# A change to a kernel

A Trainium2 kernel in Tile. Each change is traced through the code before it is run; then its result is given, and at the end why.

## The inputs

From the reference program:

~~~python
D_MODEL = 1024
BATCH = 1
SEQ = 256
DEPTH = 2
DEC_BATCH = 1
DEC_SEQ = 1024
PAST_LEN = 512
GRID_W = 64
N_REC = (DEPTH + 1) // 2
N_ATT = DEPTH // 2
POOL_WIDTH = D_MODEL // 2
POOL_WINDOWS = (2, 4, 8, 16)
POOL_GROUPS = len(POOL_WINDOWS)
POOL_GROUP_DIM = POOL_WIDTH // POOL_GROUPS
REC_WIDTH = D_MODEL // 2
REC_HEAD_DIM = 128
REC_HEADS = REC_WIDTH // REC_HEAD_DIM
CHUNK = 16
REC_IN_WIDTH = 2 * POOL_WIDTH + 5 * REC_WIDTH
REC_OUT_IN = POOL_WIDTH + REC_WIDTH
ATT_HEAD_DIM = 128
ATT_HEADS = D_MODEL // ATT_HEAD_DIM
ATT_KV_HEADS = 2
ATT_WIDTH = ATT_HEADS * ATT_HEAD_DIM
KV_WIDTH = ATT_KV_HEADS * ATT_HEAD_DIM
ATT_IN_WIDTH = 2 * ATT_WIDTH + 2 * KV_WIDTH
AXIS_DIM = ATT_HEAD_DIM // 2
Q_BLOCK = 128
ROPE_THETA = 10000.0
EPS = 1e-6
F_MIN = 1e-6
kernel_name = "hybrid_pool_hgrn2_gqa_prefix_diffusion_step"
_drawn_inputs = setup_inputs
def setup_inputs(seed: int = 0) -> dict:
    key = jax.random.key(seed)
    ks = jax.random.split(key, 21)
    f32 = jnp.float32
    def nrm(k, shape, scale):
        return jax.random.normal(k, shape, f32) * scale
    D = D_MODEL
    return {
        "x_prompt": nrm(ks[0], (BATCH, SEQ, D), 1.0),
        "x_sample": nrm(ks[1], (DEC_BATCH, DEC_SEQ, D), 1.0),
        "c": nrm(ks[2], (DEC_BATCH, D), 1.0),
        "state_hgrn": nrm(ks[3], (DEC_BATCH, N_REC, 2, REC_HEADS, REC_HEAD_DIM, REC_HEAD_DIM), 0.5),
        "cache_k": nrm(ks[4], (DEC_BATCH, N_ATT, PAST_LEN, ATT_KV_HEADS, ATT_HEAD_DIM), 1.0),
        "cache_v": nrm(ks[5], (DEC_BATCH, N_ATT, PAST_LEN, ATT_KV_HEADS, ATT_HEAD_DIM), 1.0),
        "c_ctx": nrm(ks[6], (D,), 1.0),
        "ada_w": nrm(ks[7], (DEPTH, D, 3 * D), 0.5 * D ** -0.5),
        "ada_b": nrm(ks[8], (DEPTH, 3 * D), 0.02),
        "norm_pre": 1.0 + nrm(ks[9], (DEPTH, D), 0.05),
        "norm_post": 1.0 + nrm(ks[10], (DEPTH, D), 0.05),
        "rec_w_in": nrm(ks[11], (N_REC, D, REC_IN_WIDTH), D ** -0.5),
        "rec_lb_logits": nrm(ks[12], (N_REC, 2, REC_WIDTH), 0.1),
        "rec_head_norm": 1.0 + nrm(ks[13], (N_REC, REC_HEAD_DIM), 0.05),
        "pool_w": nrm(ks[14], (N_REC, POOL_GROUPS, POOL_GROUP_DIM, POOL_GROUP_DIM), POOL_GROUP_DIM ** -0.5),
        "pool_scale": 1.0 + nrm(ks[15], (N_REC, POOL_WIDTH), 0.05),
        "rec_w_out": nrm(ks[16], (N_REC, REC_OUT_IN, D), REC_OUT_IN ** -0.5),
        "att_w_in": nrm(ks[17], (N_ATT, D, ATT_IN_WIDTH), D ** -0.5),
        "att_q_norm": 1.0 + nrm(ks[18], (N_ATT, ATT_HEAD_DIM), 0.05),
        "att_k_norm": 1.0 + nrm(ks[19], (N_ATT, ATT_HEAD_DIM), 0.05),
        "att_w_out": nrm(ks[20], (N_ATT, ATT_WIDTH, D), ATT_WIDTH ** -0.5),
    }
def setup_inputs(seed=0):
    import zlib
    import numpy as np
    out = dict(_drawn_inputs(seed))
    spreads = {}
    factors = {'state_hgrn': 8.0,
     'norm_post': 2.858,
     'rec_head_norm': 4.735,
     'pool_scale': 5.469,
     'att_q_norm': 8.0}
    for name, (base, spread) in spreads.items():
        noise = np.random.default_rng([zlib.crc32(name.encode()), seed]).standard_normal(out[name].shape)
        drawn = base * np.exp(spread * noise) if base else spread * noise
        out[name] = __import__('jax').numpy.asarray(drawn.astype(out[name].dtype))
    for name, factor in factors.items():
        out[name] = (out[name] * factor).astype(out[name].dtype)
    return out
~~~

## The kernel

This version passes the check below. Parts that the changes do not touch are left out, as marked.

~~~python
from contextlib import ExitStack
import concourse.bass as bass
import concourse.tile as tile
from concourse import mybir
from concourse._compat import with_exitstack
F32 = mybir.dt.float32
F32R = mybir.dt.float32r
I32 = mybir.dt.int32
U8 = mybir.dt.uint8
AF = mybir.ActivationFunctionType
ALU = mybir.AluOpType
AX = mybir.AxisListType
PSUM = bass.MemoryType.PSUM
DRAM = bass.MemoryType.DRAM
P = 128
D = 1024
KC = D // P
LAT = 1024
CTX = 256
TILES = ((0, 512), (512, 512), (1024, 256))
EPS = 1e-6
F_MIN = 1e-6
WINDOWS = (2, 4, 8, 16)
HEADS = 4
LEVELS = (1, 2, 4, 8, 16, 32, 64)
QHEADS = 8
HD = 128
PAST = 512
SCALE = HD ** -0.5
WPRI = 3000
# ... lines 31 to 42 stand in the diff
G_ORDER = (((0,), range(8)), ((2,), range(4)), ((2, 1), range(4, 8)), ((1,), range(4)))
MID_PB = 5
MID_P0 = 5
MID_A2 = 6
MID_PRI = 300
FPRI2 = 2000
POST_US = 3.2
POST_PC = (5.0, 5.0, 2.0)
# ... lines 51 to 58 stand in the diff
LOAD_AHEAD = 6
GATE_STEP = 2.6
GATE_US = 8.0
WIN_US = 14.0
SPLIT_AHEAD = 3
RSQRT_SEED = float(0x5F3759DF)
@with_exitstack
def kernel_body(
    ctx: ExitStack,
    tc: tile.TileContext,
    xT, cT, ada, ada_b, npre, npost, w0, lb, hnorm, pool_w, pool_s, w0o,
    w1q, w1g, w1o, qn, kn, ck, cv, st, ident_d, masks_d, rope_c, rope_s, edge_d,
    yT, nst, nk, nv,
):
# ... lines 73 to 75 left out
    cp = ctx.enter_context(tc.tile_pool(name="cp", bufs=1))
    dp = ctx.enter_context(tc.tile_pool(name="dp", bufs=1, space=DRAM))
    def const(name, src, shape):
        t = cp.tile(shape, F32, tag=name, name=name)
        dma(t, src)
# ... lines 81 to 87 left out
    def later(name, src, shape):
        t = cp.tile(shape, F32, tag=name, name=name)
        late_consts.append((t, src))
# ... lines 91 to 123 left out
    cat_d = [
        [[dp.tile([P, n], F32, tag=f"cat{l}_{k}_{i}", name=f"cat{l}_{k}_{i}") for i, (_, n) in enumerate(TILES)]
         for k in range(KC)] for l in range(2)
    ]
    x1_d = [[dp.tile([P, n], F32, tag=f"x1_{k}_{i}", name=f"x1_{k}_{i}") for i, (_, n) in enumerate(TILES)] for k in range(KC)]
    g_d = [[dp.tile([P, n], F32, tag=f"g_{k}_{i}", name=f"g_{k}_{i}") for i, (_, n) in enumerate(TILES)] for k in range(KC)]
    q_d = [[dp.tile([P, n], F32, tag=f"q_{k}_{i}", name=f"q_{k}_{i}") for i, (_, n) in enumerate(TILES)] for k in range(KC)]
    small = ctx.enter_context(tc.tile_pool(name="small", bufs=3))
    def rsqrt_cols(src, n, scale):
        v = small.tile([P, 16], F32, tag="rs_v", name="rs_v")[:, :n]
        V.tensor_scalar(v, src, scale, EPS, op0=ALU.mult, op1=ALU.add)
# ... lines 135 to 137 left out
        for _ in range(3):
# ... lines 139 to 149 left out
    def row_bcast(cols, nch, ps_bc, bc_tag):
        pb = ps_bc.tile([P, 512], F32, tag=bc_tag, name="pb")
        for c in range(nch):
            T.transpose(pb[:, c * P : (c + 1) * P], cols[:, c : c + 1].to_broadcast([P, P]), ident)
        return pb
# ... lines 155 to 219 left out
    def prenorm_apply(l, i, xs, pb, hh, hl, tp, ks=range(KC)):
        n = TILES[i][1]
        s = seq_of(i)
        for k in ks:
            t = tp.tile([P, 512], F32, tag="ht", name="ht")[:, :n]
            V.scalar_tensor_tensor(t, xs[k], a_pre[l][:, k, s : s + 1], pb[:, :n], op0=ALU.mult, op1=ALU.mult)
            A.activation(hh[k], t, AF.Identity, bias=mod[l][:, k, s : s + 1])
            V.scalar_tensor_tensor(hl[k], t, mod[l][:, k, s : s + 1], hh[k].bitcast(F32), op0=ALU.add, op1=ALU.subtract)
    def alloc_h(pool, l, lazy=False):
        def high_slot(i, k, dtype=F32R):
            return pool.tile([P, TILES[i][1]], dtype, tag=f"hh{i}_{k}", name=f"hh{l}_{i}_{k}")
        hh = [[None if lazy else high_slot(i, k) for k in range(KC)] for i in range(len(TILES))]
        hl = [[None] * KC for _ in TILES]
        def low_slot(i, k, dtype):
            return pool.tile([P, TILES[i][1]], dtype, tag=f"hl{i}_{k}", name=f"hl{l}_{i}_{k}")
        return hh, hl, low_slot, high_slot
    wp = ctx.enter_context(tc.tile_pool(name="wp", bufs=1))
    def raw_w(src, name="w_raw"):
        raw = wp.tile([P, 512], F32, tag="wr", name=name, bufs=3)
        dma(raw, src)
# ... lines 240 to 250 left out
    hp0_cm = tc.tile_pool(name="hp0", bufs=1)
    hp0 = hp0_cm.__enter__()
    hh, hl, low0, _ = alloc_h(hp0, 0)
    class Issue:
# ... lines 255 to 260 left out
        def spawn(self, prio, gen, delay=0.0):
            self.tasks.append([self.clock + delay, prio, gen])
        def run(self):
            while self.tasks or self.fills:
                best = None
                for t in self.tasks:
                    ok = t[0]() if callable(t[0]) else t[0] <= self.clock
                    if ok and (best is None or t[1] < best[1]):
                        best = t
                if best is not None:
                    r = next(best[2], None)
                    if r is None:
# ... lines 273 to 277 left out
                while self.fills and r == "end":
# ... lines 279 to 281 left out
                if r == "end" or r == "blocked":
# ... lines 283 to 287 left out
    def mm(out, lhsT, rhs, start, stop):
        T.matmul(out, lhsT, rhs, start=start, stop=stop)
        n = 1
        for x in out.shape[1:]:
            n *= x
        iss.spend(max(n, 256) / 2370.0 if lhsT.dtype == F32R else max(n, 128) / 600.0)
    def transpose(out, src):
        T.transpose(out, src, ident)
        iss.spend(0.11)
    def load_half(w, src, half, pri=WPRI, **kw):
        with tc.high_priority(offset=pri):
            raw = raw_w(src[:, half * 512 : (half + 1) * 512])
            hi, lo = split_w(raw, **kw)
        w[0].extend(hi[:, k * P : (k + 1) * P] for k in range(4))
        w[1].extend(lo[:, k * P : (k + 1) * P] for k in range(4))
    def load_w(src, pri=WPRI, **kw):
        w = [], []
# ... lines 305 to 313 stand in the diff
            mm(ps, w[1][k], rh[k], False, k == KC - 1)
            if k < KC - 1:
                yield 0
        done(ps)
        yield 0
    def chunk_fills(chunks, load, first=None):
        w = first[0] if first else load(chunks[0][0])
        for j, (src, cond, tiles) in enumerate(chunks):
            while not cond():
                yield "blocked"
            nxt = load(chunks[j + 1][0]) if j + 1 < len(chunks) else None
            for make in tiles:
                yield from make(w)
            w = nxt
    iss = Issue()
    ch, cl = [[[None] * KC for _ in TILES] for _ in range(2)]
    def cat_split(i, k, raw, lo_eng):
        n = TILES[i][1]
        ch[i][k] = hp0.tile([P, n], F32R, tag=f"hh{i}_{k}", name=f"ch{i}_{k}")
        cl[i][k] = hp0.tile([P, n], F32R, tag=f"hl{i}_{k}", name=f"cl{i}_{k}")
        A.copy(ch[i][k], raw)
        lo_eng.tensor_tensor(cl[i][k], raw, ch[i][k].bitcast(F32), op=ALU.subtract)
    cat_raw, w_mid = [], []
# ... lines 337 to 345 stand in the diff
        masks = rp.tile([P, 7, P], U8, tag="masks", name="masks")
        ORDER = (1, 0, 2)
        seen = set()
        def has(*keys):
            return lambda: all(k in seen for k in keys)
        def r1(tag, i):
            return rp.tile([P, TILES[i][1]], F32, tag=f"{tag}_{i}", name=f"{tag}_{i}")
        def r2(tag, i):
            return rp.tile([P, 2, TILES[i][1]], F32, tag=f"{tag}_{i}", name=f"{tag}_{i}")
        def silu_evac(ps, out):
            A.activation(out, ps, AF.Sigmoid)
            V.tensor_tensor(out, ps, out, op=ALU.mult)
        def halves(ap, h):
            v = ap.rearrange("p (b two h) -> p b two h", two=2, h=h)
            return v[:, :, 0, :], v[:, :, 1, :]
        def cut(t, off, ln, lev):
            x = t[:, 0, off : off + ln]
            gap = t.ap[1][0]
            return bass.AP(x.tensor, x.offset, [list(x.ap[0]), [2 * lev, ln // (2 * lev)], [lev + gap, 2], [1, lev]])
        Q, F, VT, GT, GP, U, GOT = {}, {}, {}, {}, {}, {}, {}
# ... lines 366 to 372 stand in the diff
                G.tensor_scalar(k2[:, d, :], f[:, d, :], -1.0, 1.0, op0=ALU.mult, op1=ALU.add)
# ... lines 374 to 379 stand in the diff
            yield KD_US if h else KD0_US
            pl = lv.tile([P, 512], F32, tag="lv", name="lv_d")[:, :n]
            for c in range(nch):
                s = slice(c * P, (c + 1) * P)
                mm(pl[:, s], kd[:, s], q[:, s], True, True)
            A.copy(am, pl)
            tt, off = f, 0
            def kcopy(lev):
                kc = r1("KC", i)
# ... lines 389 to 395 stand in the diff
                    s = slice(c * P, (c + 1) * P)
                    mm(pl[:, s].rearrange("p (b two h) -> p b two h", two=2, h=lev), kc[:, s],
                       cut(q2, c * P, P, lev), True, True)
                nb = n // (2 * lev)
                gap = tt.ap[1][0]
                x = cut(k2, 0, n, lev)
                t0 = tt[:, 0, 1:2]
                tk = bass.AP(t0.tensor, t0.offset, [list(t0.ap[0]), [2, nb], [gap - 1, 2], [0, lev]])
                V.tensor_tensor(x, x, tk, op=ALU.mult)
                if lev < 64:
                    kc = kcopy(2 * lev)
                shp = [P, nb, lev]
                x = halves(q2[:, 1, :], lev)[1]
                V.tensor_tensor(x, x, halves(tt[:, 0, :], 1)[0].to_broadcast(shp), op=ALU.mult)
# ... lines 410 to 431 left out
            seen.add(("got", h, i))
        def vtrans(h, i):
# ... lines 434 to 436 left out
            pt = ms.tile([P, 512], F32, tag="ms", name="vtp")[:, :n]
# ... lines 438 to 440 left out
            seen.add(("v", h, i))
        def s_tile(tag):
            return rp.tile([P, P], F32, tag=tag, name=tag, bufs=6 if tag == "SF" else 9)
        def step(s_prev, a_col, u, tag):
            s_new = s_tile(tag)
            with tc.high_priority(offset=FPRI):
                if s_prev is None:
# ... lines 448 to 451 left out
        def out(h, i, sf, sb):
            n = TILES[i][1]
            nch = n // P
            _, q2, am, _ = GOT[h, i]
            yield has(("g", h, i))
            yield lambda: len([x for x in seen if x[0] == "sq"]) < 2
            v, g = VT[i], GT[i]
            seen.add(("sq", h, i))
            po = ms.tile([P, 512], F32, tag="ms", name="po")[:, :n]
            for c in range(nch):
                s = slice(c * P, (c + 1) * P)
                ops = [(v[:, s], am[:, s])]
                if sf[c] is not None:
                    ops.append((sf[c], q2[:, 1, s]))
                if sb[c] is not None:
# ... lines 467 to 473 left out
            seen.add(("out", h, i))
# ... lines 475 to 478 left out
            seen.discard(("sq", h, i))
# ... lines 480 to 482 left out
            pb = ms.tile([P, 512], F32, tag="ms", name="pb")[:, :n]
            for c in range(nch):
                transpose(pb[:, c * P : (c + 1) * P], y[:, c : c + 1].to_broadcast([P, P]))
            with tc.high_priority(offset=FPRI):
                V.tensor_tensor(g, g, pb, op=ALU.mult)
            dma(cat_d[0][4 + h][i], g)
            seen.add(("g_used", h, i))
        def finish(h):
            sf = [None] * 10
            sb = [None] * 10
            if h:
                yield has(*[("out", h - 1, i) for i in range(3)])
# ... lines 495 to 498 left out
            def update(i, d):
# ... lines 500 to 502 left out
                pt = ms.tile([P, 512], F32, tag="ms", name="kt_p")[:, :n]
# ... lines 504 to 510 left out
                pu = ms.tile([P, 512], F32, tag="ms", name="u_p")[:, :n]
# ... lines 512 to 527 left out
            yield has(("got", h, 1), ("v", h, 1))
            yield FIN_US
            back(1, (yield from update(1, 1)))
            uf1 = rp.tile([P, 512], F32, tag="UF", name="UF")
            A.copy(uf1, (yield from update(1, 0)))
            yield has(("got", h, 0), ("v", h, 0))
            back(0, (yield from update(0, 1)))
            fwd(0, (yield from update(0, 0)))
            yield 1.0
            iss.spawn(1, out(h, 0, sf[0:4], sb[0:4]))
            yield has(("out", h, 0))
            fwd(1, uf1)
            yield 1.0
            iss.spawn(1, out(h, 1, sf[4:8], sb[4:8]))
            yield has(("got", h, 2), ("v", h, 2))
            tot = GOT[h, 2][3]
            uf = yield from update(2, 0)
            sf[9] = step(None, None, uf[:, 0:P], "SF")
            fin_f = step(sf[9], tot[:, 0, 1:2], uf[:, P : 2 * P], "SF")
            ub = yield from update(2, 1)
# ... lines 548 to 552 left out
            iss.spawn(1, out(h, 2, [None, sf[9]], [sb[8], None]))
# ... lines 554 to 557 left out
        def pool_tail(g):
            w = WINDOWS[g]
            hw = w // 2
            yield has(*[("u", g, i) for i in range(3)])
            u = U[0]
            E_ = G if g else V
            for i in (0, 1, 2):
                n = TILES[i][1]
                src, st_, tog = u[:, pos[i] - hw : pos[i] + n + hw - 1], 1, 0
                span = n + w - 1
                while st_ < w:
                    span -= st_
                    b = rp.tile([P, 528], F32, tag=f"pb{tog}", name=f"pb{tog}")[:, :span]
                    E_.tensor_tensor(b, src[:, :span], src[:, st_ : st_ + span], op=ALU.add)
                    src, st_, tog = b, st_ * 2, 1 - tog
                if i != 1:
                    E_.tensor_tensor(src[:, 0:hw], src[:, 0:hw], edge[:, g, 0:hw], op=ALU.mult)
                if i != 0 and hw > 1:
                    e = src[:, n - hw + 1 : n]
# ... lines 577 to 579 left out
                d = rp.tile([P, 528], F32, tag=f"pb{tog}", name="pd")[:, :n]
                V.scalar_tensor_tensor(
                    d, src[:, :n], 1.0 / w, u[:, pos[i] : pos[i] + n], op0=ALU.mult, op1=ALU.subtract)
                if i == 2:
                    seen.add(("u_used", g))
                yield PT_US
                yield has(("gp", g, i))
                pp = ms.tile([P, 512], F32, tag="ms", name="pp")[:, :n]
# ... lines 588 to 593 left out
                seen.add(("gp_used", g, i))
        MENG = V
        AENG = {mybir.EngineType.PE}
        def modulations():
            for l, jb in ((0, 4), (0, 5), (1, 2), (1, 0), (1, 3), (1, 1)):
                acc = [rp.tile([P, 512], F32, tag=f"macc{s}", name=f"macc{s}") for s in range(2)]
                for k in range(KC):
                    raw = ada_tile(l, jb, k, rp, "ada", 2)
                    for s in range(2):
                        if k == 0:
                            MENG.tensor_scalar(acc[s], raw, sil_c[:, k, s : s + 1], None, op0=ALU.mult)
                        else:
                            MENG.scalar_tensor_tensor(
                                acc[s], raw, sil_c[:, k, s : s + 1], acc[s], op0=ALU.mult, op1=ALU.add)
                    yield MOD_US
                pm = sm.tile([P, 16], F32, tag="sm", name="pm")[:, :8].rearrange("p (j s) -> p j s", s=2)
                for j in range(4):
                    for s in range(2):
                        mm(pm[:, j, s : s + 1], acc[s][:, j * P : (j + 1) * P], one_c, True, True)
                mod_bias(l, jb, pm)
                yield 0.0
# ... lines 615 to 629 stand in the diff
                    F[i] = r2("F", i)
                f = F[i][:, d, :]
                A.activation(f, ps, AF.Sigmoid)
# ... lines 633 to 647 stand in the diff
                silu_evac(ps, GT[i])
                seen.add(("g", h, i))
            cond = has(*[("g_used", h - 1, i) for i in range(3)]) if h else has(*[("h", i) for i in tiles])
            return w0[24 + h], cond, [pf(24 + h, i, lambda ps, i=i: done(i, ps)) for i in tiles]
        GROUPS = (3, 2, 1, 0)
        def c_u(g, tiles=(0, 1, 2)):
            def done(i, ps):
                if U.get("g") != g:
                    U["g"] = g
                    U[0] = rp.tile([P, UW], F32, tag="pu", name="pu")
                    for lo, hi in ((0, 8), (LOFF + LAT, COFF), (COFF + CTX, UW)):
                        G.memset(U[0][:, lo:hi], 0.0)
                A.copy(U[0][:, pos[i] : pos[i] + TILES[i][1]], ps)
                seen.add(("u", g, i))
            cond = has(("u_used", g + 1)) if g < 3 else has(*[("h", i) for i in tiles])
            return w0[g], cond, [pf(g, i, lambda ps, i=i: done(i, ps)) for i in tiles]
        def c_gp(g, tiles=(0, 1, 2)):
            def done(i, ps):
                GP[i] = r1("GP", i)
                silu_evac(ps, GP[i])
                seen.add(("gp", g, i))
                if g == 0 and i == 0:
                    raws = [t[:, j, :] for t in [r2(tag, 0) for tag in ("K2", "Q2", "F")] for j in range(2)]
                    raws += [r1(tag, 0) for tag in ("A", "V")]
                    for k in range(1, KC):
                        dma(raws[k], cat_d[0][k][0])
                        cat_split(0, k, raws[k], G)
                    cat_raw.append(raws[0])
                if g == 0 and i == 1:
                    w_mid.append(load_w(w0o[0], act_hi=True))
            cond = has(*[("gp_used", g + 1, i) for i in range(3)]) if g < 3 else has(*[("h", i) for i in tiles])
            return w0[4 + g], cond, [pf(4 + g, i, lambda ps, i=i: done(i, ps)) for i in tiles]
        SLOT_TAGS = (
            (("K2", 0), ("Q2", 0), ("F", 0), ("K2", 1)),
            (("Q2", 1), ("A", 0), ("A", 1), ("V", 0), ("V", 1), ("G", 0), ("G", 1)),
            (("Q", 0), ("KC", 0), ("KC", 1), ("pu", 2), ("F", 1), ("UF", 1)),
        )
        def ada_load(jb, half):
            raws = []
            for tag, i in SLOT_TAGS[half]:
                if tag in ("K2", "Q2", "F"):
                    t = r2(tag, i)
                    raws += [t[:, 0, :], t[:, 1, :]]
                elif tag in ("pu", "UF"):
                    t = rp.tile([P, i * 512], F32, tag=tag, name=tag)
                    raws += [t[:, x * 512 : (x + 1) * 512] for x in range(i)]
                else:
                    raws.append(r1(tag, i))
            for k in range(KC):
# ... lines 697 to 721 left out
        def x_rows(i, y):
            n = TILES[i][1]
            pb = ms.tile([P, 512], F32, tag="ms", name="pb")[:, :n]
            for c in range(n // P):
                transpose(pb[:, c * P : (c + 1) * P], y[:, c : c + 1].to_broadcast([P, P]))
            return pb
        def x_apply(i, pb, ks):
            n = TILES[i][1]
            s = seq_of(i)
            def low(k, t):
                hl[i][k] = low0(i, k, F32R)
                V.scalar_tensor_tensor(
                    hl[i][k], t, mod[0][:, k, s : s + 1], hh[i][k].bitcast(F32), op0=ALU.add, op1=ALU.subtract)
            held = None
            for k in ks:
                t = rp.tile([P, 512], F32, tag="kt", name="ht", bufs=2)[:, :n]
                V.scalar_tensor_tensor(t, x_of(i, k), a_pre[0][:, k, s : s + 1], pb, op0=ALU.mult, op1=ALU.mult)
                A.activation(hh[i][k], t, AF.Identity, bias=mod[0][:, k, s : s + 1])
                if held:
                    low(*held)
                held = (k, t)
            low(*held)
# ... lines 744 to 747 left out
                mm(pr[g : g + 32], sil_w[:, k, :], raws[k], k < 4, k >= 4)
                yield pause
            row = r1("GP", 0)
            A.copy(row, pr)
            yield 1.0
            pm = sm.tile([P, 16], F32, tag="sm", name="pm")[:, :8].rearrange("p (j s) -> p j s", s=2)
            for j in range(4):
                mm(pm[:, j, :], row[:, j * P : (j + 1) * P], pick, True, True)
            mod_bias(0, jb, pm)
        def small_loads():
            dma(pw_t, pool_w)
            dma(edge, edge_d)
            for t, src in late_consts:
                dma(t, src)
# ... lines 762 to 768 stand in the diff
            r2_ = ada_load(2, 0)
            x_load(1)
            r0_ = ada_load(0, 1)
            acc = rp.tile([P, 512], F32, tag="macc0", name="xacc")
            x_squares(1, acc, V)
            yield from mod_rows(2, r2_, 0.0)
            mod_pre(0, 0)
            lower_bounds()
            for j in range(3):
                load_part(j, 0)
            r3_ = ada_load(3, 0)
            r1_ = ada_load(1, 2)
            load_part(0, 1)
            load_part(1, 1)
# ... lines 783 to 785 left out
            for _ in range(XC_STEP):
                yield next(rows)
            y = x_cols(1, acc)
            yield from rows
            pb = x_rows(1, y)
            x_apply(1, pb, range(4))
            yield from mod_rows(3, r3_, 0.0)
            mod_pre(0, 1)
            seen.add("h1a")
            small_loads()
            yield 1.0
            yield from mod_rows(1, r1_, 0.0)
            x_apply(1, pb, range(4, 8))
            acc0 = rp.tile([P, 512], F32, tag="macc1", name="xacc")
            x_squares(0, acc0, V)
            yield 2.0
            seen.add(("h", 1))
            yield X0_WAIT
            y = x_cols(0, acc0)
# ... lines 805 to 817 stand in the diff
            while "h1a" not in seen:
                yield "blocked"
            gens = [make(w) for make, w, _ in parts]
            for j in range(3):
                for _ in range(4):
                    next(gens[j])
                    yield 0
                if j == 0:
                    load_part(2, 1)
            while ("h", 1) not in seen:
                yield "blocked"
            for j in range(3):
                yield from gens[j]
                if j == 0:
                    first.append(load_w(c_v(0)[0], act_hi=True))
        rest = (0, 2)
        chunks = [c(x, (1,)) for c, x in ((c_v, 0), (c_g, 0), (c_u, 3), (c_gp, 3))]
        chunks += [c_q(0, rest), c_f(0, 0, rest), c_f(0, 1, rest), c_v(0, rest)]
        for h in range(HEADS):
            g = 3 - h
            if h:
                chunks += [c_q(h), c_f(h, 0), c_f(h, 1), c_v(h)]
            ts = (0, 1, 2) if h else rest
            chunks += [c_u(g, ts), c_gp(g, ts), c_g(h, ts)] if h < 3 else [c_g(h), c_u(g), c_gp(g)]
            for j, i in enumerate(ORDER):
                iss.spawn(3 + j, levels(h, i))
# ... lines 844 to 850 stand in the diff
    AENG = {mybir.EngineType.PE, mybir.EngineType.DVE}
    with ExitStack() as es, tc.manual_schedule(engines=AENG):
        phase_a(es)
    hp_cm = tc.tile_pool(name="hp1", bufs=1, side="right", reuse_waits="tile")
    hp = hp_cm.__enter__()
    hh1, hl1, low1, high1 = alloc_h(hp, 1, lazy=True)
    MIDENG = {mybir.EngineType.PE}
    def mid_phase(es):
        ent = es.enter_context
        rp = ent(tc.tile_pool(name="rm", bufs=1, reuse_waits="tile"))
        pj = ent(tc.tile_pool(name="m_pj", bufs=4, space=PSUM, reuse_waits="tile"))
        bc = ent(tc.tile_pool(name="m_bc", bufs=2, space=PSUM, reuse_waits="tile"))
        sm = ent(tc.tile_pool(name="m_sm", bufs=1, space=PSUM, reuse_waits="tile"))
        seen = set()
        def has(*keys):
            return lambda: all(k in seen for k in keys)
# ... lines 867 to 877 left out
        def out_done(o, i, ps):
# ... lines 879 to 888 left out
            if o == KC - 1:
                iss.spawn(1 + i, post_chain(i))
        def stats(src, n):
            nch = n // P
            pc = sm.tile([P, 16], F32, tag="sm", name="pc")[:, :nch]
            for c in range(nch):
                mm(pc[:, c : c + 1], src[:, c * P : (c + 1) * P], inv_d, True, True)
# ... lines 896 to 898 left out
            pb = bc.tile([P, 512], F32, tag="bc", name="pb")[:, :n]
            for c in range(nch):
                transpose(pb[:, c * P : (c + 1) * P], y[:, c : c + 1].to_broadcast([P, P]))
            return pb
        def post_chain(i):
# ... lines 904 to 906 left out
            pb = yield from stats(acc[i], n)
            a2 = ring("acc", n, 3)
            for k in range(KC):
# ... lines 910 to 912 left out
                V.scalar_tensor_tensor(y, y, g_post[0][:, k, s : s + 1], pb, op0=ALU.mult, op1=ALU.mult)
# ... lines 914 to 922 left out
            pb = yield from stats(a2, n)
            for k in range(KC):
                y = y_of(i, k)
                t = ring("ht", n, 2)
                V.scalar_tensor_tensor(t, y, a_pre[1][:, k, s : s + 1], pb, op0=ALU.mult, op1=ALU.mult)
# ... lines 928 to 933 left out
            seen.add(("h", i))
# ... lines 935 to 940 left out
        def po(o, i):
            return lambda w: proj_fill(pj, f"po_{i}_{o}", i, w, ch[i], cl[i], lambda ps: out_done(o, i, ps))
        def pg(o, i):
            return lambda w: proj_fill(pj, f"pg_{i}_{o}", i, w, hh1[i], hl1[i], lambda ps: g_done(o, i, ps))
# ... lines 945 to 947 left out
        for tiles, os in OUT_ORDER:
            chunks += [(w0o[o], has(), [po(o, i) for i in tiles]) for o in os]
        for tiles, os in G_ORDER:
            cond = has(*[("h", i) for i in tiles])
            chunks += [(w1g[o], cond, [pg(o, i) for i in tiles]) for o in os]
        iss.fills.append(chunk_fills(chunks, lambda src: load_w(src, act_hi=True), w_mid))
        iss.run()
# ... lines 955 to 957 left out
    kvp = tc.tile_pool(name="kv", bufs=1, reuse_waits="tile")
# ... lines 959 to 971 left out
    def load_block(col):
        whs, wls = [], []
        for kk in range(KC // 2):
            with tc.high_priority(offset=WPRI):
                raw = raw_w(w1q[col, :, kk * 512 : (kk + 1) * 512])
# ... lines 977 to 980 left out
    def tok_steps(ps, i, c, w, ks=range(KC)):
        s = slice(c * P, (c + 1) * P)
        for k in ks:
# ... lines 984 to 994 left out
    def phase_b(es):
        ent = es.enter_context
        rp = ent(tc.tile_pool(name="rb", bufs=2, reuse_waits="tile"))
        pj = ent(tc.tile_pool(name="b_pj", bufs=5, space=PSUM, reuse_waits="tile"))
        tr = ent(tc.tile_pool(name="b_tr", bufs=3, space=PSUM, reuse_waits="tile"))
        seen = set()
        def has(*keys):
            return lambda: all(k in seen for k in keys)
# ... lines 1003 to 1011 left out
        def t256(tag, bufs=2):
# ... lines 1013 to 1082 left out
        def block(b):
            def make(i):
                def gen(w):
                    nch = TILES[i][1] // P
                    zs = []
                    ss = small.tile([P, 8], F32, tag="ss", name="ss")[:, : 2 * nch]
                    new = lambda c: pj.tile([P, 512], F32, tag="pj", name=f"tok_{b}_{i}_{c}")[:, :256]
                    begun = [new(c) for c in range(nch)] if i == 1 else []
                    for ks in (range(4), range(4, 6)) if begun else ():
                        for c in range(nch):
                            yield from tok_steps(begun[c], i, c, w, ks)
                    for c in range(nch):
                        ps = begun[c] if begun else new(c)
                        yield from tok_steps(ps, i, c, w, range(6 if begun else 0, KC))
                        z = t256("zr", 8)
                        A.copy(z, ps)
                        sq = t256("sq", 3)
                        A.activation(sq, ps, AF.Square)
                        V.tensor_reduce(
                            ss[:, 2 * c : 2 * c + 2], sq.rearrange("p (h d) -> p h d", d=HD), axis=AX.X, op=ALU.add)
                        zs.append(z)
                        yield 0
                    iss.spawn(b, normed(b, i, zs, ss))
                return gen
            return b, has(), [make(i) for i in (2, 0, 1)]
        def vgen(i, c):
            def gen(w):
                ps = pj.tile([P, 512], F32, tag="pj", name=f"v_{i}_{c}")[:, :256]
                yield from tok_steps(ps, i, c, w)
# ... lines 1112 to 1115 left out
        iss.spawn(9, cache(), 10.0)
        chunks = [block(b) for b in range(5)] + [(5, has(), [vgen(i, c) for i, c in vwork[:VSPLIT]])]
        iss.fills.append(chunk_fills(chunks, load_block))
        iss.run()
# ... lines 1120 to 1123 left out
    def phase_c(es):
        ent = es.enter_context
        rp = ent(tc.tile_pool(name="rc", bufs=2, reuse_waits="tile"))
        ss = ent(tc.tile_pool(name="c_s", bufs=4, space=PSUM, reuse_waits="tile"))
        pt_p = ent(tc.tile_pool(name="c_pt", bufs=2, space=PSUM, reuse_waits="tile"))
        po_p = ent(tc.tile_pool(name="c_po", bufs=2, space=PSUM, reuse_waits="tile"))
# ... lines 1130 to 1155 left out
        def unit_setup(hd, parts):
            rows = parts[-1][4] + 1
            u = dict(hd=hd, parts=parts, rows=rows, sps=[])
# ... lines 1159 to 1161 left out
        def score_part(u, x):
            hd = u["hd"]
            qc, gi, ko, kn_, row = u["parts"][x]
# ... lines 1165 to 1175 left out
        def expo_bias(u):
            u["nm"] = u["mx"]
            if u["rows"] == 1:
                u["nm"] = small.tile([P, 1], F32, tag="nm", name="nm")
                V.tensor_reduce(u["nm"], u["mx"][:, : len(u["parts"])], axis=AX.X, op=ALU.max, negate=True)
        def expo_part(u, x):
            qc, gi, ko, kn_, row = u["parts"][x]
# ... lines 1183 to 1185 left out
        def transpose_part(u, x):
            hd = u["hd"]
            if "pth" not in hd:
                if not late:
                    hp_cm.__exit__(None, None, None)
                    rt_cm = tc.tile_pool(name="rt", bufs=2, side="right", reuse_waits="tile")
# ... lines 1192 to 1199 left out
            qc, gi, ko, kn_, row = u["parts"][x]
# ... lines 1201 to 1219 left out
        def low_part(u):
            if u["lo"] is not None:
                u["lo"]()
                u["lo"] = None
        def totals(hd):
# ... lines 1225 to 1238 left out
            rd = dp.tile([n], F32, tag=f"rd{hd['h']}_{hd['i']}", name=f"rd{hd['h']}_{hd['i']}")
# ... lines 1240 to 1242 left out
        def gate_out(hd):
            if "rb" in hd:
                G.tensor_tensor(hd["g"], hd["g"], hd["rb"], op=ALU.mult)
            else:
                pb = pt_p.tile([P, 512], F32, tag="pt", name="pb")
                for c in range(hd["n"] // P):
                    T.transpose(pb[:, c * P : (c + 1) * P], hd["rcol"][:, c : c + 1].to_broadcast([P, P]), ident)
                V.tensor_tensor(hd["g"], hd["g"], pb, op=ALU.mult)
            dma(cat_d[1][hd["h"]][hd["i"]], hd["g"])
        def values(hd):
            n, groups = hd["n"], hd["groups"]
            kcs = [(gi, b) for gi, (_, kn_) in enumerate(groups) for b in range(kn_ // P)]
# ... lines 1255 to 1277 left out
        def v_items(i, c):
            def steps():
                ps = po_p.tile([P, 512], F32, tag="po", name=f"v_{i}_{c}")[:, :256]
                yield from tok_steps(ps, i, c, vw)
# ... lines 1282 to 1290 left out
        for j in range(len(work) + 1):
            cur = None
            if j < len(work):
                i, h, x = work[j]
                for i2, h2, _ in work[j : j + LOAD_AHEAD]:
                    if (i2, h2) not in heads:
                        heads[(i2, h2)] = head_setup(i2, h2)
                for i2, h2, _ in work[j : j + SPLIT_AHEAD]:
# ... lines 1299 to 1301 left out
            nt = len(prev["parts"]) if prev else 0
            ns = len(cur["parts"]) if cur else 0
# ... lines 1304 to 1317 left out
            while gated:
                gate_out(gated.pop())
            if prev:
                hd = prev["hd"]
                if (prev["parts"][-1][0] + 1) * P == hd["n"]:
# ... lines 1323 to 1329 left out
        while gated:
# ... lines 1331 to 1339 left out
    def wide(i):
        quad = lambda tag, dt: late[0].tile([P, 4, 512], dt, tag=tag, name=f"{tag}_{i}")
# ... lines 1342 to 1354 left out
    def fin_phase(es):
        ent = es.enter_context
        rp = ent(tc.tile_pool(name="rf", bufs=1, reuse_waits="tile"))
        pj = ent(tc.tile_pool(name="f_pj", bufs=4, space=PSUM, reuse_waits="tile"))
        bc = ent(tc.tile_pool(name="f_bc", bufs=2, space=PSUM, reuse_waits="tile"))
        sm = ent(tc.tile_pool(name="f_sm", bufs=1, space=PSUM, reuse_waits="tile"))
# ... lines 1361 to 1363 left out
        seen = set()
# ... lines 1365 to 1370 left out
        def later_tiles():
# ... lines 1372 to 1375 left out
            for k in range(KC):
                n = TILES[2][1]
                raw = rp.tile([P, n], F32, tag="craw", name="craw", bufs=3)
                hi, lo = [rp.tile([P, n], F32R, tag=f"{t}2_{k}", name=f"{t}2_{k}") for t in ("ch", "cl")]
# ... lines 1380 to 1384 left out
        def gates():
# ... lines 1386 to 1408 left out
            seen.add("gate")
        def post_chain(i):
# ... lines 1411 to 1420 left out
            yield lambda: "gate" in seen
            pb = bc.tile([P, 512], F32, tag="bc", name="pb")[:, :n]
            for c in range(nch):
                transpose(pb[:, c * P : (c + 1) * P], r[:, c : c + 1].to_broadcast([P, P]))
            for k in range(KC):
                y = ys[i, k]
                V.scalar_tensor_tensor(y, y, g_post[1][:, k, s : s + 1], pb, op0=ALU.mult, op1=ALU.mult)
# ... lines 1428 to 1437 left out
        def done(o, i, ps):
            n = TILES[i][1]
            if i < 2:
                y = quads[i][o // 4][:, o % 4, :]
            else:
                y = y2[o // 2][:, o % 2, :]
            ys[i, o] = y
            with tc.high_priority(offset=FPRI2):
                sq = ring("sq", n, 3) if o else ring("acc", n, 2)
                acc.setdefault(i, sq)
                A.activation(sq, ps, AF.Square)
                A.copy(y, ps)
            if o:
                (V if i == 2 else G).tensor_tensor(acc[i], acc[i], sq, op=ALU.add)
            if o == KC - 1:
                iss.spawn(i, post_chain(i))
        def loader(key):
            if w_first:
                return w_first.pop()
            return load_w(w1o[key[0]], act_hi=True, lo_eng=V if key[1] == (2,) else G)
        def po(o, i):
            return lambda w: proj_fill(pj, f"po_{i}_{o}", i, w, fh[i], fl[i], lambda ps: done(o, i, ps))
        iss.spawn(9, later_tiles())
        iss.spawn(8, gates())
        always = lambda: True
        chunks = [((o, i), always, [po(o, x) for x in i]) for i, os in FIN_ORDER for o in os]
        iss.fills.append(chunk_fills(chunks, loader))
        iss.run()
    with fin_stack, ExitStack() as es, tc.manual_schedule(engines={mybir.EngineType.PE}):
        fin_phase(es)
_INS = ["xT", "cT", "ada", "ada_b", "npre", "npost", "w0", "lb", "hnorm", "pool_w", "pool_s", "w0o",
        "w1q", "w1g", "w1o", "qn", "kn", "ck", "cv", "st", "ident", "masks", "rope_c", "rope_s", "edge"]
_OUTS = [("yT", (P, KC, LAT + CTX)), ("nst", (2, HEADS, P, P)), ("nk", (CTX, 256)), ("nv", (CTX, 256))]
def _constants():
# ... lines 1472 to 1481 left out
    col = (t % 64).astype(np.float32)
    inv = np.float32(10000.0) ** (-np.arange(0, 64, 2, dtype=np.float32) / np.float32(64))
    inv = inv.astype(np.float32)
    ang = np.concatenate([row[:, None] * inv[None, :], col[:, None] * inv[None, :]], axis=-1)
# ... lines 1486 to 1497 left out
def _layout(i):
# ... lines 1499 to 1503 left out
    out = {
# ... lines 1505 to 1510 left out
        "w0": cols(f["rec_w_in"][0]),
# ... lines 1512 to 1527 left out
def kernel(**inputs):
    import numpy as np
    import concourse.bacc as bacc
    from concourse.bass_utils import run_bass_kernel_spmd
# ... lines 1532 to 1534 left out
    for name in _INS:
        a = data[name]
        arrays[f"in_{name}"] = a
        args.append(nc.dram_tensor(f"in_{name}", a.shape, mybir.dt.from_np(a.dtype), kind="ExternalInput").ap())
    for name, shape in _OUTS:
        args.append(nc.dram_tensor(f"out_{name}", shape, F32, kind="ExternalOutput").ap())
# ... lines 1541 to 1550 left out
~~~

## The check

Each version is built for the chip and then run in the instruction-level simulator with its race detector on. The run must end, and the outputs must be finite and agree with the reference within bounds. A version can fail by a data race, a semaphore race, a deadlock, NaN or inf, wrong values, a read of memory that it has not written, or a refusal by the build. The simulator fills memory that was never written with NaN and refuses most reads of bytes that still belong to an earlier tile. Tile gives a tile its slot at its first write; tiles of one tag take their slots in the order in which the code first writes them, while other ready work may be reordered; a deadlock over slots is found when the kernel is built. The race detector takes semaphore waits and drains, with what follows from them, as order. Queue order serves between TensorE's matmuls and transposes, except in the row-tile case below; on another engine it does not order a compute instruction's write after an earlier compute instruction's read, whatever the distance. It also counts as data races, when nothing orders them, two engines on one PSUM bank and 32-partition quadrant, reads included; two matmuls from different row tiles of one tiling mode into one bank and quadrant; and two Pool instructions in which different Q7 cores both read or both write the same 16 partitions, the cores being counted from each operand's start partition. A wait on an engine's compute instruction covers its earlier compute instructions. Most reads of SBUF or PSUM bytes last written under another tensor's name are refused, padding included.

## Change 1, to the kernel above

~~~diff
--- before.py
+++ after.py
@@ -31,12 +31,12 @@
 VSPLIT = 7
 VLEFT = 1
 XC_STEP = 4
-X0_WAIT = 8.5
-X2_WAIT = 12.0
+X0_WAIT = 5.0
+Q2_US = 4.0
 PT_US = 6.5
 KT_US = 1.2
 PB_US = 4
-FIN_US = 2
+FIN_US = 3.2
 VT_US = 1.5
 PC_US = 2.5
 OUT_ORDER = (((0,), range(8)), ((2, 1), range(4)), ((2,), range(4, 8)), ((1,), range(4, 8)))
@@ -51,8 +51,9 @@
 FIN_ORDER = (((0,), range(8)), ((1, 2), range(2)), ((1,), range(2, 8)), ((2,), range(2, 8)))
 WXB = 10
 FPRI = 300
-KD0_US = 18
-KD_US = 5
+KD0_US = 6
+KD_US = 6.5
+L1_US = 2.4
 ROPE_US = 14
 LEV_US = 7
 MOD_US = 6
@@ -305,9 +306,9 @@
         for half in range(2):
             load_half(w, src, half, pri, **kw)
         return w
-    def proj_fill(pool, name, i, w, rh, rl, done):
+    def proj_fill(pool, name, i, w, rh, rl, done, tag="pj"):
         n = TILES[i][1]
-        ps = pool.tile([P, 512], F32, tag="pj", name=name)[:, :n]
+        ps = pool.tile([P, 512], F32, tag=tag, name=name)[:, :n]
         for k in range(KC):
             mm(ps, w[0][k], rh[k], k == 0, False)
             mm(ps, w[0][k], rl[k], False, False)
@@ -337,9 +338,9 @@
     def phase_a(es):
         ent = es.enter_context
         rp = ent(tc.tile_pool(name="ra", bufs=1, reuse_waits="tile"))
-        pj = ent(tc.tile_pool(name="a_pj", bufs=3, space=PSUM, reuse_waits="tile"))
+        pj = ent(tc.tile_pool(name="a_pj", bufs=2, space=PSUM, reuse_waits="tile"))
         lv = ent(tc.tile_pool(name="a_lv", bufs=2, space=PSUM, reuse_waits="tile"))
-        ms = ent(tc.tile_pool(name="a_ms", bufs=2, space=PSUM, reuse_waits="tile"))
+        ms = ent(tc.tile_pool(name="a_ms", bufs=3, space=PSUM, reuse_waits="tile"))
         sm = ent(tc.tile_pool(name="a_sm", bufs=1, space=PSUM, reuse_waits="tile"))
         pw_t = rp.tile([P, 4, P], F32, tag="pw", name="pw_t")
         edge = rp.tile([P, 4, 16], F32, tag="edge", name="edge")
@@ -366,7 +367,7 @@
         def levels(h, i):
             n = TILES[i][1]
             nch = n // P
-            yield has(("f", h, 1, i), ("out", h - 1, i)) if h else has(("f", h, 1, i), ("h", 2))
+            yield has(("f", h, 1, i), ("out", h - 1, i)) if h else has(("f", h, 1, i))
             q, f = Q[i], F[i]
             k2 = r2("K2", i)
             for d in range(2):
@@ -374,6 +375,7 @@
             kd = r1("KC", i)
             G.tensor_tensor(kd, k2[:, 0, :], k2[:, 1, :], op=ALU.add)
             q2 = r2("Q2", i)
+            yield 0.0 if h else Q2_US
             V.tensor_tensor(q2[:, 0, :], q, f[:, 1, :], op=ALU.mult)
             V.tensor_tensor(q2[:, 1, :], q, f[:, 0, :], op=ALU.mult)
             am = r1("A", i)
@@ -389,7 +391,7 @@
                 A.copy(kc.rearrange("p (b two h) -> p b two h", two=2, h=lev), cut(k2, 0, n, lev))
                 return kc
             kc = kcopy(1)
-            yield 1.0
+            yield L1_US
             for li, lev in enumerate(LEVELS):
                 pl = lv.tile([P, 512], F32, tag="lv", name=f"lv_{lev}")[:, :n]
                 for c in range(nch):
@@ -615,15 +617,21 @@
             mod_post(0)
             mod_pre(1, 0)
             mod_pre(1, 1)
-        def pf(oc, i, done):
-            return lambda w: proj_fill(pj, f"pj_{oc}_{i}", i, w, hh[i], hl[i], done)
+        def pf(oc, i, done, key=None, spare=False):
+            def make(w):
+                while key is not None and key not in seen:
+                    yield "blocked"
+                yield from proj_fill(ms if spare else pj, f"pj_{oc}_{i}", i, w, hh[i], hl[i], done, "ms" if spare else "pj")
+            return make
+        def after(kind, h, i):
+            return (kind, h - 1, i) if h else None
         def c_q(h, tiles=ORDER):
             def done(i, ps):
                 Q[i] = r1("Q", i)
                 silu_evac(ps, Q[i])
-            cond = has(*[("got", h - 1, i) for i in range(3)]) if h else has(*[("h", i) for i in tiles])
-            return w0[8 + h], cond, [pf(8 + h, i, lambda ps, i=i: done(i, ps)) for i in tiles]
-        def c_f(h, d, tiles=ORDER):
+            cond = has() if h else has(*[("h", i) for i in tiles])
+            return w0[8 + h], cond, [pf(8 + h, i, lambda ps, i=i: done(i, ps), after("got", h, i)) for i in tiles]
+        def c_f(h, d, tiles=ORDER, spare=False):
             col = d * 4 + h
             def done(i, ps):
                 if d == 0:
@@ -633,15 +641,16 @@
                 A.activation(f, f, AF.Identity, bias=lo_b[:, col : col + 1], scale=one_lo[:, col : col + 1])
                 G.tensor_scalar(f, f, F_MIN, 1.0, op0=ALU.max, op1=ALU.min)
                 seen.add(("f", h, d, i))
-            cond = has(*[("got", h - 1, i) for i in range(3)]) if h else has(*[("h", i) for i in tiles])
-            return w0[12 + col], cond, [pf(12 + col, i, lambda ps, i=i: done(i, ps)) for i in tiles]
+            cond = has() if h else has(*[("h", i) for i in tiles])
+            return w0[12 + col], cond, [
+                pf(12 + col, i, lambda ps, i=i: done(i, ps), after("got", h, i), spare) for i in tiles]
         def c_v(h, tiles=ORDER):
             def done(i, ps):
                 VT[i] = r1("V", i)
                 A.copy(VT[i], ps)
                 iss.spawn(2, vtrans(h, i))
-            cond = has(*[("out", h - 1, i) for i in range(3)]) if h else has(*[("h", i) for i in tiles])
-            return w0[20 + h], cond, [pf(20 + h, i, lambda ps, i=i: done(i, ps)) for i in tiles]
+            cond = has() if h else has(*[("h", i) for i in tiles])
+            return w0[20 + h], cond, [pf(20 + h, i, lambda ps, i=i: done(i, ps), after("out", h, i)) for i in tiles]
         def c_g(h, tiles=(0, 1, 2)):
             def done(i, ps):
                 GT[i] = r1("G", i)
@@ -762,7 +771,7 @@
             mf = rp.tile([P, 7, P], F32, tag="mf", name="mf")
             dma(mf, masks_d)
             G.tensor_scalar(masks, mf, 1.0, 0.0, op0=ALU.mult, op1=ALU.add)
-        parts = [(make, ([], []), src) for src, _, (make,) in (c_q(0, (1,)), c_f(0, 0, (1,)), c_f(0, 1, (1,)))]
+        parts = [(make, ([], []), src) for src, _, (make,) in (c_q(0, (1,)), c_f(0, 0, (1,)), c_f(0, 1, (1,), True))]
         def load_part(j, half):
             load_half(parts[j][1], parts[j][2], half, 0, act_hi=True)
         def opening():
@@ -805,13 +814,18 @@
             acc2 = rp.tile([P, 512], F32, tag="macc0", name="xacc")[:, :CTX]
             x_squares(2, acc2, V)
             yield 3.5
-            x_apply(0, x_rows(0, y), range(KC))
-            seen.add(("h", 0))
+            pb = x_rows(0, y)
+            x_apply(0, pb, range(4))
             yield 4.0
             y = x_cols(2, acc2)
-            yield X2_WAIT
-            x_apply(2, x_rows(2, y), range(KC))
-            yield 1.0
+            yield 2.0
+            x_apply(0, pb, range(4, 8))
+            seen.add(("h", 0))
+            yield 8.0
+            pb = x_rows(2, y)
+            for ks in (range(4), range(4, 8)):
+                x_apply(2, pb, ks)
+                yield 4.0
             seen.add(("h", 2))
         first = []
         def opening_fill():
@@ -844,7 +858,7 @@
             iss.spawn(0, finish(h))
             iss.spawn(8, pool_tail(g))
         iss.spawn(0, opening())
-        iss.spawn(9, modulations(), 95.0)
+        iss.spawn(9, modulations(), 150.0)
         iss.fills.append(opening_fill())
         iss.fills.append(chunk_fills(chunks, lambda src: load_w(src, act_hi=True), first))
         iss.run()
~~~

### Trace

1. Hunks in order.
 - Constants: X0_WAIT, FIN_US, KD0_US and KD_US change, X2_WAIT goes, Q2_US and L1_US arrive.
 - `proj_fill` gains `tag="pj"`.
 - PSUM pools: `a_pj` 3 to 2, `a_ms` 2 to 3.
 - `levels`: head 0 drops `("h", 2)`; a yield is placed before the Q2 writes; `yield 1.0` becomes `L1_US`.
 - `pf` gains a per-tile key and a `spare` route into `ms`; `c_q`, `c_f`, `c_v` move their whole-chunk condition into that key (tags Q, F, V).
 - `parts`: the third entry is spare.
 - `opening`: `x_apply` for tiles 0 and 2 runs in halves, with `pb` (tag ms) held over yields.
 - `modulations` starts at 150.

2. Banks. Each `[P, 512]` F32 tile fills one 2 KiB bank. After: 2 + 2 + 3 + 1 = 8; before: 3 + 2 + 2 + 1 = 8. The Trainium skill's PSUM page gives 8 banks per partition, so the pools fit exactly. The spare tile has the shape of the other `ms` tiles and stays within one bank.

3. Names. X2_WAIT's printed use is removed with it. Q2_US and L1_US are defined at module level. `yield 0.0 if h else Q2_US` yields a number, as `modulations` already does. `spare` is passed only as `c_f(0, 1, (1,), True)`, where the third argument is `tiles`. `po` and `pg` calls still match `proj_fill`, with the default tag.

4. Three accumulations are open together in `opening_fill`: each generator runs four k steps after "h1a", then stops until `("h", 1)`. Do two `pj` banks suffice? Q takes one, F direction 0 the second, F direction 1 goes to `ms`. Each bank holds one group with `start` at k == 0, so no group clears another's bits. Inside `make` the key is None for head 0, so each `next` performs one k step as before. The count holds.

5. Can `ms` run dry there? `pb` of `x_rows(1, y)` is held from before "h1a" until `x_apply(1, pb, range(4, 8))`. With the spare tile, at most two slots are held and at least one is free. Before, one of two was held and one was free. `mod_rows` runs in that window; the pool of its `pr` is on a left-out line. From `ms` it needs a single free slot, as before. The headroom is unchanged.

6. `pb` of tile 0 is now held over `yield 4.0`, `x_cols(2, acc2)` and `yield 2.0`. PE and DVE keep issue order, so an `ms` tile needing that slot with a DVE reader issued before the second half would be a cycle. Times from `("h", 1)`: the three generators have 16 k steps of 3 matmuls left, 512/2370 = 0.216 us each, so about 10.4 us in all, and with the opening's own PE work in between the spare tile ends near 11.7. `x_rows(0, y)` comes at 5.0 + 3.5 = 8.5 or later, the second half at 14.5 or later. `c_v(0, (1,))` starts only after the spare tile is finished, and then spawns `vtrans`, one `ms` tile. `finish(0)` needs `("got", 0, 1)`, which comes after seven levels. So at most two of three slots are used. No cycle is found. Tile 2 holds `pb` over only one `yield 4.0`, with the same few users.

7. Halved `x_apply`. `held` is flushed by `low(*held)` at the end of each call, so hl 0 to 3 and 4 to 7 are all written. `kt` has two slots: t0, t1, low0, t2, low1; never three live. `("h", 0)` is added after range(4, 8), and `("h", 2)` after both halves. `c_q(0, rest)` still needs both, so every read of `hh[i][k]` and `hl[i][k]` follows its write. Closed.

8. `levels(0, 1)` may now run before `("h", 2)`. Are its inputs written? `f` and Q of tile 1 come from the finished fills, since `("f", 0, 1, 1)` is last. `masks` is written by `G.tensor_scalar(masks, mf, ...)` under `small_loads()`, called before `("h", 1)`; that precedes it in code, so Tile orders the read. K2_1, Q2_1, KC_1, A_1 and F_1 last served `ada_load` tiles; their readers, `mod_rows` 3, 0 and 1, are all issued before `("h", 1)`. The slots can be released. The storage behind `x_of` is on left-out lines; the lazy `low0(i, k, dtype)` is consistent with hl slots, which `levels` does not use.

9. Is `kt` or another tag shared with `finish(0)` while `x_apply(2)` runs? `("h", 2)` falls near 8.5 + 4 + 2 + 8 + 4 + 4 = 30.5. Got for tile 1 is roughly 11.7 + 4 + 6 + 2.4 plus the level yields, presumably 6 x 7 = 42, though that yield is not printed: about 66. They do not overlap.

10. Per-tile keys. Q tile i is rewritten only after `("got", h-1, i)`; its readers are the Q2 products at the start of `levels`, and the added yield precedes got. F tile i likewise is worked on until got. `GOT[h, 2][3]`, the totals, is built on left-out lines; whether it views F is not shown. The old condition also allowed F to be rewritten after got while `finish` was reading, so nothing printed points to a view.

11. V tile i is rewritten after `("out", h-1, i)`. `finish` calls update(1,·) and update(0,·) before the outs for 0 and 1, and update(2,·) before out 2, so every reader of V tile i is issued by then. First trip h = 1: tile 1 blocks on out(0, 1), which needs `("g", 0, 1)` from an earlier chunk. Last trip h = 3: out(2, i) needs c_g(2), also earlier in `chunks`. `yield "blocked"` mid-chunk passes through `yield from make(w)` and is the value the loop already handles. The fill queue cannot block itself.

12. Weights: loading still precedes each chunk's tiles by one, since `nxt = load(...)` keeps its place; early conditions only shift it. A load waits on matmuls issued earlier and on the splits of earlier raw tiles.

13. The end of phase A: `c_gp(0)` tile 0 allocates K2_0, Q2_0, F_0, A_0, V_0 and loads `cat_d[0][k][0]` for k up to 7, the last written in `out(3, 0)`. Its printed condition is only `gp_used(1)`; no key names out(3, 0). Does the shift put it ahead? From f(3, 1, 0) the fills still owe part of c_f, then c_v, c_g, c_u and a tile of c_gp, about 13 us per chunk: about 47 us, plus PE time of levels and outs, about 25 or more. Tile 0 needs 6.5 + 2.4 + about 42, then finish. The new delays cost about 4 us. c_v(3) and c_g(3) can still block on head 2, which delays the fills. The margin is thin and rests on left-out yields; no printed line shows it crossed.

14. Weighing. Banks, slots, halves and keys close by lines. The riskiest access is the cat load in step 13, held by timing in the issue clock; next is `pb` of tile 0, closed by three `ms` slots. Nothing certain to fail was found, so a pass is forecast, with an unwritten or reused read at step 13 as the main alternative.

Verdict before the run: it passes the check (chance of passing: 66 in 100).

### Result

The version produced NaN or inf.

~~~text
NonfiniteError: cat0_7_0_116 has 65536 nan elements, 100%
~~~

## Trying a fix

Step 13 found this fault. `cat0_7_0` is `cat_d[0][7][0]`, and 65536 is its whole 128 x 512, so `c_gp(0)` read it before `out(3, 0)` stored it. The per-tile keys moved the fills forward. Tile 0 of `c_gp(0)` has to wait for `("g_used", 3, 0)`.

~~~diff
--- before.py
+++ after.py
@@ -686,5 +686,7 @@
                     w_mid.append(load_w(w0o[0], act_hi=True))
             cond = has(*[("gp_used", g + 1, i) for i in range(3)]) if g < 3 else has(*[("h", i) for i in tiles])
-            return w0[4 + g], cond, [pf(4 + g, i, lambda ps, i=i: done(i, ps)) for i in tiles]
+            return w0[4 + g], cond, [
+                pf(4 + g, i, lambda ps, i=i: done(i, ps), ("g_used", HEADS - 1, 0) if g == 0 and i == 0 else None)
+                for i in tiles]
         SLOT_TAGS = (
             (("K2", 0), ("Q2", 0), ("F", 0), ("K2", 1)),
~~~

`("g_used", 3, 0)` is added after the store to `cat_d[0][7][0]`, so the load follows it in code and Tile orders the pair. Readers of K2, Q2, A and V of tile 0 are then issued too. `out(3, 0)` needs only chunks ahead of `c_gp(0)`, and no PSUM tile is taken while blocked, so no cycle appears. The remaining risk is a second fault in unprinted users of F or `ms`, which the NaN hid. Chance of passing: 85 in 100.

The patched version passed the check.

The run confirms that the read before the store is gone and that nothing it hid fails this check; the patched version was not run on a chip. The key cures the fault. It gives up the overlap of that projection, and of tiles 1 and 2 queued behind it, with head 3's output for tile 0. "The per-tile keys moved the fills forward" is not isolated by any run, since several delays changed too. The printed code shows no second place to mend.

## Why change 1 failed

Code order decides: a read written into the program before its write gets no dependency on it, so it takes unwritten DRAM. Before the change only timing kept the last chunk late: `c_q(3)`, `c_f(3, ·)` and `c_v(3)` waited as whole chunks for head 2's three tiles. A chip would be harmed too, since the load would fetch stale DRAM; the Trainium skill's DMA page orders a dependent DMA only by the first one's completion semaphore.

The trace in hindsight. Step 13 found the exact place and closed it wrongly. It noted "no key names out(3, 0)", then asked "Does the shift put it ahead?" and ended "no printed line shows it crossed", treating a rough time estimate as protection. Its figures could not settle it: fills owing about 47 us, plus 25 for PE work, stood against 6.5 + 2.4 + 42 us and then `finish` and `out`, whose yields before the store (`FIN_US` 3.2, one of 1.0, the waits in `out` and those on left-out lines) were not added. For h = 3 the start of `levels(3, 0)` also waits on `("out", 2, 0)`, and `finish(3)` on all three outs of head 2, which the sum passed over.

Printed code showed that `has(*[("gp_used", g + 1, i) for i in range(3)])` and the conditions of head 3's earlier chunks name only head 2 or group 1, never `out(3, 0)`. The diff loosens some of them with `cond = has() if h`, which lets the fills start sooner. Step 14's "held by timing in the issue clock" and the forecast of a pass followed from the same gap.

Step 10 is also incomplete where it says that the readers of Q tile i "are the Q2 products at the start of `levels`". `mm(pl[:, s], kd[:, s], q[:, s], True, True)` reads it too, after the `KD_US` yield. That read still comes before got, so the step's conclusion about Q stands.

To carry over. When a change loosens conditions or delays in a generator scheduler, find each read whose write comes from another task, and require that the code itself puts the write first, for example by a key set after it; an estimate of issue times is not an order, because Tile tracks only writes already issued.
